# A change to a kernel

A Trainium2 kernel in Tile. Each change is traced through the code before it is run; then its result is given, and at the end why.

## The inputs

From the reference program:

~~~python
D_MODEL = 1024
BATCH = 1
SEQ = 256
DEPTH = 1
PLE_DIM = 256
GMLP_WIDTH = 1024
GMLP_GROUPS = 8
GMLP_CHUNK = 128
MOBA_HEADS = 8
MOBA_HEAD_DIM = 128
MOBA_WIDTH = MOBA_HEADS * MOBA_HEAD_DIM
MOBA_BLOCK = 256
MOBA_TOPK = 3
MOBA_QCHUNK = 32
REL_BUCKETS = 32
REL_MAX_DISTANCE = 1024
PEER_HEADS = 8
PEER_N_KEYS = 128
PEER_N_EXPERTS = PEER_N_KEYS * PEER_N_KEYS
PEER_TOPK = 16
PEER_KEY_DIM = 256
PEER_KEY_HALF = PEER_KEY_DIM // 2
PEER_TOK_CHUNK = 128
IN_WIDTHS = (GMLP_WIDTH, GMLP_WIDTH, MOBA_WIDTH, MOBA_WIDTH, MOBA_WIDTH, D_MODEL, D_MODEL)
IN_TOTAL = sum(IN_WIDTHS)
LN_EPS = 1e-5
NEG_INF = -1e30
_first_inputs = first_inputs
_narrow_inputs = first_inputs
DEPTH_2 = 2
N_MIXERS = 3
HEAD_DIM = 64
N_HEADS = D_MODEL // HEAD_DIM
D_FF = 4 * D_MODEL
ROPE_THETA = 10000.0
NORM_EPS = 1e-6
NEG_INF_2 = -1e30
NSA_KV_GROUPS = 4
NSA_CMP_LEN = 32
NSA_CMP_STRIDE = 16
NSA_CMP_HIDDEN = 4 * HEAD_DIM
NSA_SEL_LEN = 64
NSA_TOP_N = 16
NSA_WINDOW = 512
NSA_SEL_QBLOCK = 32
def setup_inputs(seed=0):
    out = dict(first_inputs(seed))
    for name, value in second_inputs(seed + 1).items():
        if name != "x":
            out[name + "_2"] = value
    for name, value in third_inputs(seed + 2).items():
        if name != "x":
            out[name + "_3"] = value
    return out
def setup_inputs(seed=0):
    import zlib
    import numpy as np
    out = dict(_drawn_inputs(seed))
    spreads = {}
    factors = {'norm_g_2': 8.0,
     'nsa_cmp_pos_2': 6.475,
     'fox_b_f_2': 3.433,
     'c_3': 3.462,
     'ada_w_3': 3.309,
     'ada_b_3': 8.0,
     'norm1_w_3': 8.0,
     'norm2_w_3': 8.0,
     'final_norm_w_3': 7.536,
     'm_w_in_3': 7.485,
     'm_i_bias_3': 24.396,
     'm_f_bias_3': 8.0,
     'm_conv_w_3': 8.0,
     'm_conv_b_3': 64.0,
     'm_norm_w_3': 8.0,
     'm_w_out_3': 7.55,
     'h_w_in_3': 6.355,
     'h_norm_w_3': 64.0,
     'h_w_out_3': 6.298,
     'ffn_w_gate_3': 6.019,
     'ffn_w_up_3': 5.619,
     'ffn_w_down_3': 5.657,
     'moe_router_3': 8.0,
     'moe_w_gate_3': 8.0,
     'moe_w_up_3': 7.524,
     'moe_w_down_3': 7.494}
    for name, (base, spread) in spreads.items():
        noise = np.random.default_rng([zlib.crc32(name.encode()), seed]).standard_normal(out[name].shape)
        drawn = base * np.exp(spread * noise) if base else spread * noise
        out[name] = jnp.asarray(drawn.astype(out[name].dtype))
    for name, factor in factors.items():
        out[name] = (out[name] * factor).astype(out[name].dtype)
    return out
~~~

## The kernel

This version passes the check below. Parts that the changes do not touch are left out, as marked.

~~~python
import math
from contextlib import ExitStack, contextmanager
from itertools import chain
import numpy as np
import concourse.bacc as bacc
import concourse.bass as bass
import concourse.tile as tile
from concourse import mybir
from concourse.bass_utils import run_bass_kernel_spmd
F32 = mybir.dt.float32
F32R = mybir.dt.float32r
I32 = mybir.dt.int32
U32 = mybir.dt.uint32
AF = mybir.ActivationFunctionType
OP = mybir.AluOpType
# ... lines 16 to 18 left out
T = 256
D = 1024
KT = D // 128
# ... lines 22 to 27 left out
ADDS = 4
LNV = 8
# ... lines 30 to 39 left out
        self.parts, self.at, self.n = [], {}, 0
# ... lines 41 to 45 left out
        self.at[name] = (self.n, a.shape[1])
# ... lines 47 to 104 left out
def prepare(**a):
# ... lines 106 to 161 left out
    vec.add("fnw", tcol(a["final_norm_w_3"]))
# ... lines 163 to 183 left out
class Core:
# ... lines 185 to 211 left out
    def V(self, n):
        o, k = self.vec_at[n]
        return self.vecs[:, o:o + k]
    def big(self, shape=None, dt=F32, nm="a"):
# ... lines 216 to 218 left out
            t = self.sm.tile([128, WCH], dt, tag="wide", bufs=self.wide, name=self.name(nm))
        if shape is None:
# ... lines 221 to 229 left out
    def phase(self, name, wide, kept=()):
        before = self.wide, self.sm, self.kept
        self.wide = wide
# ... lines 233 to 235 left out
        self.wide, self.sm, self.kept = before
    def small(self, shape, dt=F32, tag="s", bufs=2):
        pool = self.base if tag in BASE else self.kept.get(tag, self.sm)
        return pool.tile([128] + list(shape), dt, tag=tag, bufs=bufs, name=self.name(tag))
# ... lines 240 to 298 left out
    def add_sum(self, ps, col, x, first, last, ones="onesD", square=True):
        nc = self.nc
        n = x.shape[-1] // 128
        if square:
            sq = self.small([n * 128], tag="sqk", bufs=2)
            nc.scalar.activation(sq, x, AF.Square)
            x = sq
        for i in range(n):
            nc.tensor.matmul(ps[:, col + i:col + i + 1], x[:, i * 128:i * 128 + 128], self.C(ones)[:, :1],
                             start=first and i == 0, stop=last, skip_group_check=True)
# ... lines 309 to 320 left out
        self.nc.scalar.activation(self.small([1], tag="warm"), x, AF.Sqrt)
# ... lines 322 to 326 left out
    def rows_add(self, ps, x, first, last):
        self.nc.tensor.matmul(ps, self.C("onesD"), x, start=first, stop=last)
    def rstd_rows(self, sums, eps):
        return self.spread(self.ms_ps()[:, :T], self.rstd(sums[:, :2], eps))
# ... lines 331 to 335 left out
    def rms(self, x, sums, g, b=None, eps=1e-6):
        nc = self.nc
        r = self.rstd_rows(self.fold(sums), eps)
        hi, lo = self.big([KT, T], F32R, nm="nhi"), self.big([KT, T], F32R, nm="nlo")
        for k in range(KT):
            y = self.small([T], tag="yk", bufs=3)
            nc.vector.scalar_tensor_tensor(y, x[:, k], g[:, k:k + 1], r, op0=OP.mult, op1=OP.mult)
            if b is None:
# ... lines 344 to 348 left out
    def rms_whole(self, x, sums, g, b=None, eps=1e-6, out=None):
        nc = self.nc
        r = self.rstd_rows(self.fold(sums), eps)
        for k in range(KT):
            nc.vector.scalar_tensor_tensor(out[:, k], x[:, k], g[:, k:k + 1], r, op0=OP.mult, op1=OP.mult)
            if b is not None:
                nc.scalar.activation(out[:, k], out[:, k], AF.Identity, bias=b[:, k:k + 1])
        return out
    def layer_norm(self, r, mean, g, b, g_next=None):
        nc = self.nc
        sq = Squares(self, nc.vector)
# ... lines 360 to 364 left out
        if g_next is not None:
# ... lines 366 to 368 left out
        rs = self.rstd_rows(self.fold(sq), 1e-5)
        hi, lo = (self.big([KT, T], F32R, nm="lhi"), self.big([KT, T], F32R, nm="llo"))
        sq = Squares(self)
        for k in range(KT):
# ... lines 373 to 376 left out
            eng = nc.vector if k < LNV else nc.gpsimd
            eng.tensor_scalar(r[:, k], y, g[:, c], b[:, c], op0=OP.mult, op1=OP.add)
            if g_next is None:
# ... lines 380 to 385 left out
    def transpose(self, out, in_):
        self.nc.tensor.transpose(out, in_, self.C("ident"))
    def add_normed(self, x, src, gm, sq, g=None):
        nc = self.nc
        r = self.rstd_rows(self.fold(sq), 1e-6)
        rs = self.small([T], tag="rsb", bufs=1)
        nc.scalar.activation(rs, r, AF.Copy)
        nxt = Squares(self, None if g is not None else nc.vector)
        parts = (self.big([KT, T], F32R, nm="nhi"), self.big([KT, T], F32R, nm="nlo")) if g is not None else None
        for k in range(KT):
            m = self.small([T], tag="yk", bufs=3)
            nc.vector.scalar_tensor_tensor(m, src(k), gm[:, k:k + 1], rs, op0=OP.mult, op1=OP.mult)
            eng = nc.vector if k < ADDS else nc.gpsimd
            eng.tensor_tensor(x[:, k], x[:, k], m, op=OP.add)
            if g is not None:
                self.scaled(x, k, g, parts)
            if k % 2:
                nxt.add(x[:, k - 1:k + 1])
        return nxt, parts
    def scaled(self, x, k, g, parts):
        hi, lo = parts[0][:, k], parts[1][:, k]
        self.nc.scalar.activation(hi, x[:, k], AF.Copy, scale=g[:, k:k + 1])
        self.nc.vector.scalar_tensor_tensor(lo, x[:, k], g[:, k:k + 1], hi, op0=OP.mult, op1=OP.subtract)
    def fold(self, sq):
        ps = self.sums()
        n = len(sq.tiles)
        for i, t in enumerate(sq.tiles):
            for f in range(2):
                self.add_sum(ps, 0, t[:, f], i + f == 0, i == n - 1 and f == 1, square=False)
        return ps
    def inverse(self, sums, eps=1e-6):
        r = self.rstd(sums[:, :2], eps)
        col, row = self.small([2], tag="icol", bufs=1), self.small([T], tag="irow", bufs=1)
        self.nc.vector.tensor_copy(col, r)
        self.nc.scalar.activation(row, self.spread(self.ms_ps()[:, :T], r), AF.Copy)
        return col, row
    def accumulate(self, w, hid, ys, first, last, dts=range(8)):
        for dt in dts:
            cs = slice(dt * 128, dt * 128 + 128)
            self.mm3(ys[dt // 2][:, dt % 2], (w[0][:, cs], w[1][:, cs]), hid,
                     first and dt % 2 == 0, last, skip_group_check=True)
    def long_sum(self, n, hidden, srcs):
        ys = [self.ac_ps().rearrange("p (f t) -> p f t", f=2) for _ in range(4)]
        hs = {}
        for j in range(n + 1):
            if j < n:
                hs[j] = hidden(j)
            if j >= 1:
                i = j - 1
                w = self.wsplit(srcs[i], 2)
                h = hs.pop(i)
                dts = [range(8)] if i < n - 1 else [range(b, b + 1) for b in range(8)]
                for part in dts:
                    for f in range(2):
                        self.accumulate(w[f], (h[0][:, f], h[1][:, f]), ys, i == 0 and f == 0,
                                        i == n - 1 and f == 1, part)
        return ys
    def log_sigmoid(self, out, z):
        nc = self.nc
        nc.scalar.activation(out, z, AF.Abs)
        nc.scalar.activation(out, out, AF.Sigmoid)
        nc.scalar.activation(out, out, AF.Ln)
        nc.vector.scalar_tensor_tensor(out, z, 0.0, out, op0=OP.min, op1=OP.add)
class Squares:
    def __init__(self, c, eng=None):
        self.c, self.tiles, self.n, self.eng = c, [], 0, eng or c.nc.gpsimd
    def add(self, x):
        c = self.c
        if self.n == 3:
            sq = c.small([2, T], tag="sq2", bufs=3)
            for f in range(2):
                c.nc.scalar.activation(sq[:, f], x[:, f], AF.Square)
            self.tiles.append(sq)
            return
        sq = c.small([2, T], tag="sq2", bufs=3)
        c.nc.scalar.activation(sq, x, AF.Square)
        if self.n == 0:
            self.tiles.append(sq)
        else:
            self.eng.tensor_tensor(self.tiles[0], self.tiles[0], sq, op=OP.add)
# ... lines 466 to 477 stand in the diff
    with c.phase("peer", 0):
        return peer(c, x, hs, ada)
def mixers1(c, x):
    nc, d = c.nc, c.d
    alpha = 2.0 ** 0.25
    xT = d["xT"].rearrange("p (k t) -> p k t", k=KT)
    first = c.wsplit(d["w_va"][0], KT, [(x[:, h:h + 4], xT[:, h:h + 4]) for h in (0, 4)])
    xs = (c.big([KT, T], F32R, nm="xhi"), c.big([KT, T], F32R, nm="xlo"))
    for k in range(KT):
        c.split(x[:, k], xs[0][:, k], xs[1][:, k])
    def row(i, eng=nc.scalar):
        r = c.big([D], nm="row")
        src = d["rows"]
        eng.dma_start(r, bass.AP(tensor=src.tensor, offset=src.offset + i * D, ap=[[0, 128], [1, D]]))
        return r
    va = c.big([2, D], nm="va")
    for j in range(4):
        ps = c.tok_chunk(d["w_va"][j], xs, w=None if j else first)
        if j == 0:
            bva = row(0, nc.sync)
        if j == 2:
            c.load_constants()
        f = slice(j * 256, j * 256 + 256)
        nc.vector.tensor_tensor(va[:, :, f], ps, bva[:, None, f].to_broadcast([128, 2, 256]), op=OP.add)
        nc.scalar.activation(va[:, :, f], va[:, :, f], AF.Gelu)
    st = c.small([2, 16], tag="bn")
    for i in range(2):
        for j in range(2):
            nc.vector.bn_stats(st[:, i, j * 6:j * 6 + 6], va[:, i, j * 512:j * 512 + 512])
        nc.vector.bn_aggr(st[:, i, 12:14], st[:, i, 0:12].rearrange("p (a b) -> p a b", a=2))
    sc = c.small([2, 4], tag="bn2")
    nc.vector.tensor_scalar(sc[:, :, 0:1], st[:, :, 13:14], 1e-5, None, op0=OP.add)
    nc.scalar.activation(sc[:, :, 1:2], sc[:, :, 0:1], AF.Sqrt)
    nc.vector.reciprocal(sc[:, :, 2:3], sc[:, :, 1:2])
    nc.vector.tensor_tensor(sc[:, :, 3:4], sc[:, :, 0:1], sc[:, :, 2:3], op=OP.mult)
    nc.vector.tensor_tensor(sc[:, :, 3:4], sc[:, :, 3:4], sc[:, :, 2:3], op=OP.mult)
    nc.vector.tensor_scalar(sc[:, :, 3:4], sc[:, :, 3:4], -0.5, 1.5, op0=OP.mult, op1=OP.add)
    nc.vector.tensor_tensor(sc[:, :, 3:4], sc[:, :, 3:4], sc[:, :, 2:3], op=OP.mult)
    lg, lb = row(2), row(3)
    L = 383
    rows, low = c.big([8, 256], nm="relw"), c.small([L - 256], tag="bv", bufs=1)
    nc.gpsimd.memset(low, NEG)
    for h in range(0, 8, 2):
        ps = c.ms_ps().rearrange("p (h l) -> p h l", h=2)
        for i in range(2):
            nc.tensor.matmul(ps[:, i], c.V("rel_bias")[:32, h + i:h + i + 1].to_broadcast([32, 128]),
                             c.C("onehot")[:32, :], start=True, stop=True)
        nc.scalar.activation(rows[:, h:h + 2], ps, AF.Copy)
    scr = c.dr.tile([128, 8, L], F32, name="relb")
    nc.scalar.dma_start(scr[:, :, :256], rows)
    nc.scalar.dma_start(scr[:, :, 256:], low[:, None, :].to_broadcast([128, 8, L - 256]))
    for i in range(2):
        nc.vector.tensor_scalar(va[:, i], va[:, i], st[:, i, 12:13], sc[:, i, 3:4], op0=OP.subtract, op1=OP.mult)
        nc.vector.tensor_tensor(va[:, i], va[:, i], lg, op=OP.mult)
        nc.vector.tensor_tensor(va[:, i], va[:, i], lb, op=OP.add)
    u = c.big([KT, T], nm="u")
    for j in range(4):
        ps = c.lin_chunk(d["w_u"][j], xs)
        for f in range(2):
            g = 2 * j + f
            nc.scalar.activation(u[:, g], ps[:, f], AF.Gelu, bias=c.V("b_u")[:, g:g + 1])
    ws = c.big([8, 128], nm="ws")
    nc.scalar.dma_start(ws, d["gm_ws"].rearrange("p (g t) -> p g t", g=8))
    nc.gpsimd.affine_select(out=ws, in_=ws, pattern=[[0, 8], [1, 128]], base=0, channel_multiplier=-1,
                            compare_op=OP.is_ge, fill=0.0)
    bs = c.big([8, 128], nm="bs")
    src = d["gm_bs"]
    nc.scalar.dma_start(bs, bass.AP(tensor=src.tensor, offset=src.offset, ap=[[0, 128], [128, 8], [1, 128]]))
    a = (c.big([KT, T], F32R, nm="ahi"), c.big([KT, T], F32R, nm="alo"))
    for g in range(8):
        ps = c.ms_ps()[:, :256].rearrange("p (n t) -> p n t", n=2)
        for n in range(2):
            nc.tensor.matmul(ps[:, n], va[:, n, g * 128:g * 128 + 128], ws[:, g], start=True, stop=True)
        s = c.small([2, 128], tag="sg")
        nc.vector.tensor_tensor(s, ps, bs[:, g:g + 1, :].to_broadcast([128, 2, 128]), op=OP.add)
        s = s.rearrange("p n t -> p (n t)")
        nc.vector.tensor_tensor(u[:, g], u[:, g], s, op=OP.mult)
        c.split(u[:, g], a[0][:, g], a[1][:, g])
    q, k = c.big([KT, T], nm="q"), c.big([KT, T], nm="k")
    for j in range(4):
        ps = c.lin_chunk(d["w_q"][j], xs)
        for f in range(2):
            h = 2 * j + f
            nc.vector.tensor_scalar(q[:, h], ps[:, f], c.V("b_q")[:, h:h + 1], 128.0 ** -0.5, op0=OP.add, op1=OP.mult)
        ps = c.lin_chunk(d["w_k"][j], xs)
        for f in range(2):
            h = 2 * j + f
            nc.vector.tensor_scalar(k[:, h], ps[:, f], c.V("b_k")[:, h:h + 1], None, op0=OP.add)
# ... lines 566 to 613 left out
    for j in range(4):
        parts = []
        for gate, proj, src in (("ga", "pa", a), ("gb", "pb", o)):
            ps = c.lin_chunk(d["w_" + gate][j], xs)
            sg = c.small([2, 256], tag="sgm", bufs=3)
            for f in range(2):
                g = 2 * j + f
                nc.scalar.activation(sg[:, f], ps[:, f], AF.Sigmoid, bias=c.V("b_" + gate)[:, g:g + 1])
# ... lines 622 to 636 left out
    return c.layer_norm(x, mean, c.V("ln1_g"), c.V("ln1_b"))[1]
# ... lines 638 to 648 left out
def route(c, tt, tops, topi, eT, gT):
# ... lines 650 to 658 left out
    for dst, src, eng in ((cand, ts, nc.vector), (code, ti, nc.gpsimd)):
        for i in range(8):
            o, n = OFFS[i], ROWS[i]
            eng.tensor_tensor(dst[:, :, o:o + n], src[:, :, 1, :n],
                              src[:, :, 0, i:i + 1].to_broadcast([128, 8, n]), op=OP.add)
        o = OFFS[8]
        eng.tensor_tensor(dst[:, :, o:], src[:, :, 0, 8:16], src[:, :, 1, 0:1].to_broadcast([128, 8, 8]), op=OP.add)
# ... lines 666 to 704 left out
def peer(c, h, hs, ada):
# ... lines 706 to 724 left out
    return c.layer_norm(h, mean, c.V("ln2_g"), c.V("ln2_b"), c.V("ng00"))
# ... lines 726 to 771 left out
def embed(c, h, hs, ex):
# ... lines 773 to 779 left out
    for j in range(4):
# ... lines 781 to 792 left out
        for f in range(2):
            g = 2 * j + f
            nc.scalar.activation(sg[:, f], pg[:, f], AF.Sigmoid, bias=c.V("ple_b_gate")[:, g:g + 1])
# ... lines 796 to 869 left out
def squared_relu(c, x, sq, hs, l, g=None):
    nc, d = c.nc, c.d
    ps0, inv = [], []
    def evac(ps):
# ... lines 874 to 877 left out
        nc.scalar.activation(s, r, AF.Square)
# ... lines 879 to 881 left out
    def hidden(j):
        ps = c.lin_chunk(d[f"up{l}"][j], hs)
        if j == 0:
            inv.append(c.inverse(c.fold(sq)))
# ... lines 886 to 890 left out
    return c.add_normed(x, lambda k: ys[k // 2][:, k % 2], c.V(f"ng{l}3"), squares, g)
# ... lines 892 to 916 left out
def nsa(c, x, sq, hs):
# ... lines 918 to 928 left out
    col, row = c.inverse(c.fold(sq))
# ... lines 930 to 939 left out
    cpos = c.V("cpos").rearrange("p (v h l) -> p v h l", v=2, h=2)
    w2 = c.V("cw2").rearrange("p (v f e) -> p v f e", v=2, f=2)
    def compress():
        for kv, (src, eng) in enumerate(((kc, nc.vector), (vc, nc.gpsimd))):
            for g in range(4):
                rows = HALF[g % 2]
                for lh in range(2):
                    s_ = src[rows, g // 2, lh * 16:lh * 16 + 240].rearrange("p (c l) -> p l c", l=16)
                    eng.tensor_tensor(win[HALF[lh], kv, :, g * 15:g * 15 + 15], s_,
# ... lines 949 to 1106 left out
    return out_proj(c, d["nsa_out"], o, x, c.V("ng01"), c.V("ng02"))
def fox(c, x, sq, hs):
# ... lines 1109 to 1115 left out
    col, row = c.inverse(c.fold(sq))
# ... lines 1117 to 1187 left out
    return out_proj(c, d["fox_out"], o, x, c.V("ng11"), c.V("ng12"))
def block2(c, x, sq, hs):
    with c.phase("nsa", 8):
        sq, hs = nsa(c, x, sq, hs)
    with c.phase("mlp0", 8):
        sq, hs = squared_relu(c, x, sq, hs, 0, c.V("ng10"))
    with c.phase("fox", 8):
        sq, hs = fox(c, x, sq, hs)
    with c.phase("mlp1", 8):
        return squared_relu(c, x, sq, hs, 1)[0]
class Modulation:
    def __init__(self, c, mod):
        self.c, self.mod, self.at = c, mod, 0
# ... lines 1201 to 1207 left out
    def step(self):
# ... lines 1209 to 1214 left out
        for i in range(2):
            o = 2 * q + i
            nc.vector.scalar_tensor_tensor(w[:, i], w[:, i], 1.0, self.cond, op0=OP.mult, op1=OP.mult,
                                           accum_out=self.mod[:, l, o:o + 1])
        if q == 23:
            nc.vector.tensor_tensor(self.mod[:, l], self.mod[:, l], c.V(f"ada_b{l}"), op=OP.add)
def modulated(c, x, sums, w, scale, shift, out=None):
# ... lines 1222 to 1224 left out
    if out is None:
        return c.rms(x, sums, g, shift)
    return c.rms_whole(x, sums, g, shift, out=out)
def mlstm(c, x, sums, mod):
    nc, d = c.nc, c.d
    causal = c.C("causal")
    hs = modulated(c, x, sums, c.V("n1w0"), mod[:, 0, 8:16], mod[:, 0, 0:8])
# ... lines 1232 to 1234 left out
    cw = c.V("conv_w").rearrange("p (a b) -> p a b", a=8)
    for j in range(4):
# ... lines 1237 to 1241 left out
        for f in range(2):
            ct = 2 * j + f
            nc.vector.tensor_scalar(y[:, f], pad[:, f, 0:T], cw[:, ct, 0:1], c.V("conv_b")[:, ct:ct + 1],
# ... lines 1245 to 1276 left out
    hd = Heads(c, og, c.V("m_nw"))
# ... lines 1278 to 1281 left out
        nc.gpsimd.tensor_scalar(rr[:, 0:128], c.C("after"), lf[:, 0, h:h + 1], None, op0=OP.mult)
        nc.scalar.activation(rr[:, 128:256], c.C("one"), AF.Copy, scale=lf[:, 1, h:h + 1])
        nc.gpsimd.tensor_scalar(rr[:, 256:384], c.C("after"), lf[:, 1, h:h + 1], None, op0=OP.mult)
# ... lines 1285 to 1338 left out
    return hd.out(x, d["m_out"], mod[:, 0, 16:24])
class Heads:
# ... lines 1341 to 1345 left out
    def take(self, h, po):
        c = self.c
        sq = c.small([T], tag="sqk", bufs=2)
        c.nc.scalar.activation(sq, po, AF.Square)
# ... lines 1350 to 1365 left out
def gated_out(c, x, op, src, mgate, each=None):
    nc = c.nc
    squares = Squares(c)
    for j in range(4):
        ps = c.lin_chunk(src[j], op, apart=j == 3)
        if j and each is not None:
# ... lines 1372 to 1376 left out
    if each is not None:
# ... lines 1378 to 1387 left out
def swiglu(c, x, sums, mod):
    nc, d = c.nc, c.d
    hs = modulated(c, x, sums, c.V("n2w0"), mod[:, 0, 32:40], mod[:, 0, 24:32])
    ys = c.long_sum(11, lambda j: gated_hidden(c, d["ffn_gu"], j, hs), d["ffn_d"])
    return add_gated(c, x, ys, mod[:, 0, 40:48])
def gated_hidden(c, src, j, hs, gate=None):
    nc = c.nc
    h = (c.small([2, T], F32R, tag="hhi"), c.small([2, T], F32R, tag="hlo"))
    for i in range(2):
# ... lines 1397 to 1400 left out
        if gate is not None:
# ... lines 1402 to 1404 left out
def hgrn(c, x, sums, mod):
# ... lines 1406 to 1410 left out
    hs = modulated(c, x, sums, c.V("n1w1"), mod[:, 1, 8:16], mod[:, 1, 0:8])
# ... lines 1412 to 1500 left out
    hd = Heads(c, g, c.V("h_nw"))
    sq = {}
# ... lines 1503 to 1515 left out
    route = Router(c, x, mod)
    return route.finish(hd.out(x, d["h_out"], mod[:, 1, 16:24], route.add))
class Router:
    def __init__(self, c, x, mod):
        self.c, self.x = c, x
        nc = c.nc
        shift, scale = mod[:, 1, 24:32], mod[:, 1, 32:40]
        self.g = c.small([KT], tag="mg")
        nc.vector.scalar_tensor_tensor(self.g, scale, 1.0, c.V("n2w1"), op0=OP.add, op1=OP.mult)
        self.rw = c.V("router").rearrange("p (k e) -> p k e", k=KT)
        self.xg = c.hn.tile([128, KT, T], F32, tag="hn", bufs=2, name=c.name("xg"))
        self.xt = c.big([2, D], nm="xt")
        self.row = c.small([D], tag="shift", bufs=1)
        for b in range(2):
            ps = c.spread(c.ac_ps(), shift[:, 4 * b:4 * b + 4])
            nc.scalar.activation(self.row[:, b * 512:b * 512 + 512], ps, AF.Copy)
        ps = c.ac_ps()[:, :8]
        for k in range(KT):
            nc.tensor.matmul(ps, shift[:, k:k + 1].to_broadcast([128, 128]), self.rw[:, k], start=k == 0, stop=k == KT - 1)
        self.bias = c.small([8], tag="rbias", bufs=1)
        nc.vector.tensor_copy(self.bias, ps)
        self.lg = c.mm_ps()[:8, :T]
    def add(self, j):
        c, nc = self.c, self.c.nc
        for k in (2 * j, 2 * j + 1):
            nc.scalar.activation(self.xg[:, k], self.x[:, k], AF.Copy, scale=self.g[:, k:k + 1])
        ps = c.ac_ps().rearrange("p (a b) -> p a b", a=2)
        for f in range(2):
            k = 2 * j + f
            nc.tensor.matmul(self.lg, self.rw[:, k], self.xg[:, k], start=k == 0, stop=k == KT - 1)
            for tt in range(2):
                c.transpose(ps[:, tt, f * 128:f * 128 + 128], self.xg[:, k, tt * 128:tt * 128 + 128])
        nc.scalar.activation(self.xt[:, :, j * 256:j * 256 + 256], ps, AF.Copy)
    def finish(self, sq):
        c, nc = self.c, self.c.nc
        r = c.rstd(c.fold(sq)[:, :2], 1e-6)
        lt = c.small([T], tag="lt", bufs=1)
        nc.scalar.activation(lt[:8], self.lg, AF.Copy)
        pt = c.ac_ps()[:, :16].rearrange("p (a e) -> p a e", a=2)
        lg = c.small([2, 8], tag="lg", bufs=1)
        for tt in range(2):
            nc.tensor.transpose(pt[:, tt], lt[:8, tt * 128:tt * 128 + 128], c.C("ident")[:8, :8])
        for tt in range(2):
            nc.vector.scalar_tensor_tensor(lg[:, tt], pt[:, tt], r[:, tt:tt + 1], self.bias, op0=OP.mult, op1=OP.add)
        found = places(c, lg)
        parts = (c.big([2, D], F32R, nm="xhi"), c.big([2, D], F32R, nm="xlo"))
        for tt in range(2):
            for a in range(0, D, 512):
                w = slice(a, a + 512)
                t = self.xt[:, tt, w]
                nc.vector.scalar_tensor_tensor(t, t, r[:, tt:tt + 1], self.row[:, w], op0=OP.mult, op1=OP.add)
                c.split(t, parts[0][:, tt, w], parts[1][:, tt, w])
        return parts, found
def places(c, lg):
    nc = c.nc
    top, tf, mk = (c.hold([2, 8], t) for t in ("top", "tf", "mk"))
    ti = c.hold([2, 8], "ti", U32)
    oh = c.hold([2, 2, 8], "oh")
    for tt in range(2):
        nc.vector.max(top[:, tt], lg[:, tt])
        nc.vector.max_index(ti[:, tt], top[:, tt], lg[:, tt])
    nc.vector.tensor_copy(tf, ti)
    nc.vector.tensor_tensor(oh, c.C("iota")[:, None, None, :8].to_broadcast([128, 2, 2, 8]),
                            tf[:, :, 0:2, None].to_broadcast([128, 2, 2, 8]), op=OP.is_equal)
    nc.vector.tensor_tensor(mk, oh[:, :, 0], oh[:, :, 1], op=OP.add)
    ps = c.ms_ps()[:, :32]
    both = mk.rearrange("p a e -> p (a e)")
    nc.tensor.matmul(ps[:, 0:16], c.C("upto"), both, start=True, stop=False, skip_group_check=True)
    nc.tensor.matmul(ps[:, 8:16], c.C("one"), mk[:, 0], start=False, stop=True, skip_group_check=True)
    slot, gt = (c.hold([2, 8], t) for t in ("slot", "gt"))
    nc.vector.tensor_tensor(slot, mk, ps[:, 0:16].rearrange("p (a e) -> p a e", a=2), op=OP.mult)
    nc.vector.tensor_scalar(slot, slot, -1.0, None, op0=OP.add)
    w = c.hold([2, 4], "w")
    nc.vector.tensor_tensor(w[:, :, 1:2], top[:, :, 1:2], top[:, :, 0:1], op=OP.subtract)
    nc.scalar.activation(w[:, :, 1:2], w[:, :, 1:2], AF.Exp)
    nc.vector.tensor_scalar(w[:, :, 2:3], w[:, :, 1:2], 1.0, None, op0=OP.add)
    nc.vector.reciprocal(w[:, :, 0:1], w[:, :, 2:3])
    nc.vector.tensor_tensor(w[:, :, 1:2], w[:, :, 1:2], w[:, :, 0:1], op=OP.mult)
    nc.vector.tensor_tensor(oh, oh, w[:, :, 0:2, None].to_broadcast([128, 2, 2, 8]), op=OP.mult)
    nc.vector.tensor_tensor(gt, oh[:, :, 0], oh[:, :, 1], op=OP.add)
    ps = c.ms_ps()[:, :8]
    for tt in range(2):
        nc.tensor.matmul(ps, c.C("one"), mk[:, tt], start=tt == 0, stop=tt == 1)
    most = c.hold([1], "most")
    nc.vector.tensor_reduce(most, ps, axis=AX.X, op=OP.max)
    mosti = c.hold([1], "mosti", I32)
    nc.vector.tensor_copy(mosti, most)
    return slot, gt, mosti
def moe(c, x, xt, found, mod):
# ... lines 1605 to 1617 stand in the diff
    if first:
        io = c.small([128], tag="iota2", bufs=1)
        nc.vector.tensor_scalar(io, iota, float(first), None, op0=OP.add)
        iota = io
    mm = nc.tensor.matmul
    def gather(pr):
        pm = c.small([2, 2, 128], F32R, tag="pm")
        for i in range(2):
            for tt in range(2):
                nc.vector.tensor_scalar(pm[:, tt, i], iota, slot[:, tt, 2 * pr + i:2 * pr + i + 1], None, op0=OP.is_equal)
        xe = tuple(c.big([KT, 2, 128], F32R, nm="xe") for _ in range(2))
        for k in range(KT):
            ps = c.ac_ps().rearrange("p (a n) -> p a n", a=2)
            cs = slice(k * 128, k * 128 + 128)
            for b in range(2):
                for tt in range(2):
                    mm(ps[:, b], xt[b][:, tt, cs], pm[:, tt].rearrange("p a n -> p (a n)"),
                       start=tt == 0, stop=tt == 1)
            nc.scalar.activation(xe[0][:, k], ps[:, 0].rearrange("p (a n) -> p a n", a=2), AF.Copy)
            nc.vector.tensor_copy(xe[1][:, k], ps[:, 1].rearrange("p (a n) -> p a n", a=2))
        return [[t[:, :, i] for t in xe] for i in range(2)]
    def back(e):
        sp = c.ac_ps()[:, :T]
        for tt in range(2):
            pg = c.small([128], tag="pg")
            nc.vector.tensor_scalar(pg, iota, slot[:, tt, e:e + 1], gt[:, tt, e:e + 1], op0=OP.is_equal, op1=OP.mult)
            c.transpose(sp[:, tt * 128:tt * 128 + 128], pg)
        s = (c.small([T], F32R, tag="shi"), c.small([T], F32R, tag="slo"))
        c.split(sp, s[0], s[1])
        return s
    def gate_up(e, j, xe):
        n = 512 if j < 5 else 256
        ps = c.mm_ps()[:, :n]
        for u in range(n // 256):
            ks = WCH // n
            w = c.wsplit(d["moe_gu"][e, 2 * j + u], ks)
            for k in range(ks):
                kk = u * ks + k
                mm(ps, xe[0][:, kk], w[k][0], start=kk == 0, stop=False)
                mm(ps, xe[1][:, kk], w[k][0], start=False, stop=False)
                mm(ps, xe[0][:, kk], w[k][1], start=False, stop=kk == KT - 1)
        m = n // 2
        h = c.small([256], tag="eh", bufs=3)[:, :m]
        nc.scalar.activation(h, ps[:, :m], AF.Silu)
        nc.vector.tensor_tensor(h, h, ps[:, m:], op=OP.mult)
        return h
    def turn(j, h, hT):
        m = h.shape[-1] // 128
        tp = c.ac_ps()[:, :m * 128]
        for i in range(m):
            c.transpose(tp[:, i * 128:i * 128 + 128], h[:, i * 128:i * 128 + 128])
        c.split(tp.rearrange("p (a n) -> p a n", n=128), hT[0][:, 2 * j:2 * j + m], hT[1][:, 2 * j:2 * j + m])
    def down(e, j, hT, half):
        m = 2 if j < 5 else 1
        w = c.wsplit(d["moe_d"][e, :, 2 * j * D:(2 * j + m) * D], m)
        for i in range(m):
            f = 2 * j + i
            for b in range(2):
                cs = slice(b * 512, b * 512 + 512)
                mm(half[b], hT[0][:, f], w[i][0][:, cs], start=f == 0, stop=False)
                mm(half[b], hT[1][:, f], w[i][0][:, cs], start=False, stop=False)
                mm(half[b], hT[0][:, f], w[i][1][:, cs], start=False, stop=f == 10)
    def scatter(ye, S, sq=None):
        for b in range(4):
            ps = c.ac_ps().rearrange("p (f t) -> p f t", f=2)
            for f in range(2):
                k = 2 * b + f
                cs = slice(k * 128, k * 128 + 128)
                c.mm3(ps[:, f], (ye[0][:, cs], ye[1][:, cs]), S, True, True)
            for f in range(2):
                k = 2 * b + f
                nc.vector.scalar_tensor_tensor(x[:, k], ps[:, f], mgate[:, k:k + 1], x[:, k], op0=OP.mult, op1=OP.add)
# ... lines 1690 to 1695 stand in the diff
        hs = {}
        for j in range(6):
            hs[j] = gate_up(e, j, xe)
            if j:
                turn(j - 1, hs.pop(j - 1), hT)
            if j == 2 and late:
                scatter(*late.pop())
            if j == 4:
                S = back(e)
        half = [c.ms_ps(), c.ms_ps()]
        for j in range(6):
            down(e, j, hT, half)
            if j == 0:
                turn(5, hs.pop(5), hT)
            if j == 2 and not todo and e < 7:
                todo = gather(e // 2 + 1)
        ye = (c.small([D], F32R, tag="yhi", bufs=1), c.small([D], F32R, tag="ylo", bufs=1))
        for b in range(2):
            cs = slice(b * 512, b * 512 + 512)
            c.split(half[b], ye[0][:, cs], ye[1][:, cs])
        late.append((ye, S))
    scatter(*late.pop(), sq)
def block3(c, x, sums, mod, out):
    with c.phase("mlstm", 9):
        sums = mlstm(c, x, sums, mod)
    with c.phase("ffn", 8):
        sums = swiglu(c, x, sums, mod)
    with c.phase("hgrn", 10):
        xt, found = hgrn(c, x, sums, mod)
    with c.phase("moe", 4):
        sq = moe(c, x, xt, found, mod)
        r = c.rstd_rows(c.fold(sq), 1e-6)
        for k in range(KT):
            c.nc.vector.scalar_tensor_tensor(x[:, k], x[:, k], c.V("fnw")[:, k:k + 1], r, op0=OP.mult, op1=OP.mult)
            if k % 2:
                c.nc.sync.dma_start(out[:, (k - 1) * T:(k + 1) * T], x[:, k - 1:k + 1].rearrange("p k t -> p (k t)"))
def build(nc, tc, dram, vec_at, out):
    with ExitStack() as ctx:
        c = Core(tc, ctx, dram, vec_at)
        x = c.keep.tile([128, KT, T], F32, name="x")
        mod = c.keep.tile([128, 2, 48], F32, name="mod")
        ada = Modulation(c, mod)
        sums, hs = block1(c, x, ada)
        sums = block2(c, x, sums, hs)
        block3(c, x, sums, mod, out)
def kernel(x, p, w_in, b_in, gmlp_ln_g, gmlp_ln_b, gmlp_w_s, gmlp_b_s, w_proj_a, w_proj_b, w_out,
           ln1_g, ln1_b, rel_bias, peer_w_q, peer_sub_keys, peer_u, peer_v, ple_w_proj, ple_w_gate,
           ple_b_gate, ln2_g, ln2_b, norm_g_2, mlp_w_up_2, mlp_w_down_2, nsa_w_in_2, nsa_cmp_pos_2,
           nsa_cmp_w1_2, nsa_cmp_w2_2, nsa_w_out_2, fox_w_in_2, fox_b_f_2, fox_w_out_2, swa_w_in_2,
           swa_b_in_2, swa_sinks_2, swa_w_out_2, swa_b_out_2, c_3, ada_w_3, ada_b_3, norm1_w_3,
           norm2_w_3, final_norm_w_3, m_w_in_3, m_i_bias_3, m_f_bias_3, m_conv_w_3, m_conv_b_3,
           m_norm_w_3, m_w_out_3, h_w_in_3, h_lb_logits_3, h_norm_w_3, h_w_out_3, ffn_w_gate_3,
           ffn_w_up_3, ffn_w_down_3, moe_router_3, moe_w_gate_3, moe_w_up_3, moe_w_down_3):
    arrays, vec_at = prepare(**{k: v for k, v in locals().items()})
    nc = bacc.Bacc("TRN2", target_bir_lowering=False, num_devices=1, dynamic_dma_scratch_size=4096)
    dram = {k: nc.dram_tensor("in_" + k, v.shape, mybir.dt.from_np(v.dtype), kind="ExternalInput").ap()
            for k, v in arrays.items()}
    out = nc.dram_tensor("out_y", (128, KT * T), F32, kind="ExternalOutput").ap()
    with tile.TileContext(nc) as tc:
        build(nc, tc, dram, vec_at, out)
    if not nc.is_finalized():
        nc.finalize()
    r = run_bass_kernel_spmd(nc, [{"in_" + k: v for k, v in arrays.items()}], core_ids=[0])
    y = np.asarray(r.results[0]["out_y"]).reshape(128, KT, T)
    return np.ascontiguousarray(y.transpose(2, 1, 0)).reshape(1, T, D)
~~~

## The check

Each version is built for the chip and then run in the instruction-level simulator with its race detector on. The run must end, and the outputs must be finite and agree with the reference within bounds. A version can fail by a data race, a semaphore race, a deadlock, NaN or inf, wrong values, a read of memory that it has not written, or a refusal by the build. The simulator fills memory that was never written with NaN and refuses most reads of bytes that still belong to an earlier tile. Tile gives a tile its slot at its first write; tiles of one tag take their slots in the order in which the code first writes them, while other ready work may be reordered; a deadlock over slots is found when the kernel is built.

## Change 1, to the kernel above

~~~diff
--- before.py
+++ after.py
@@ -466,12 +466,6 @@
         if self.n == 2:
             c.warm_sqrt(sq[:, 0, :1])
         self.n += 1
-    def again(self, x):
-        a, b = self.tiles
-        for j in range(4):
-            self.c.nc.scalar.activation(b if j else a, x[:, 2 * j:2 * j + 2], AF.Square)
-            if j in (1, 2):
-                self.eng.tensor_tensor(a, a, b, op=OP.add)
 def block1(c, x, ada):
     with c.phase("mix1", 9):
         hs = mixers1(c, x)
@@ -1605,13 +1599,13 @@
     nc, d = c.nc, c.d
     slot, gt, mosti = found
     sq = Squares(c, nc.vector)
-    experts_of(c, x, mod, xt, slot, gt, 0, sq)
-    n = nc.values_load(mosti[0:1, 0:1], min_val=0, max_val=T)
-    with c.tc.If(n > 128):
-        experts_of(c, x, mod, xt, slot, gt, 128)
-        sq.again(x)
+    def crowded():
+        n = nc.values_load(mosti[0:1, 0:1], min_val=0, max_val=T)
+        with c.tc.If(n > 128):
+            experts_of(c, x, mod, xt, slot, gt, 128)
+    experts_of(c, x, mod, xt, slot, gt, 0, sq, crowded)
     return sq
-def experts_of(c, x, mod, xt, slot, gt, first, sq=None):
+def experts_of(c, x, mod, xt, slot, gt, first, sq=None, between=None):
     nc, d = c.nc, c.d
     iota = c.C("iota")
     mgate = mod[:, 1, 40:48]
@@ -1690,6 +1684,8 @@
             if sq is not None:
                 sq.add(x[:, 2 * b:2 * b + 2])
     todo, late = gather(0), []
+    if between is not None:
+        between()
     for e in range(8):
         xe = todo.pop(0)
         hT = tuple(c.small([11, 128], F32R, tag=t) for t in ("ehi", "elo"))
~~~

### Trace

1. The diff, in order.
   - Hunk 1 removes `Squares.again`, which wrote `tiles[0]` and `tiles[1]` (tag "sq2") from x.
   - Hunk 2, in `moe`, moves `values_load(mosti[0:1, 0:1])` and the `If(n > 128)` into `crowded()`, drops `sq.again(x)`, and passes `crowded` to the first `experts_of`.
   - Hunk 2 also gives `experts_of` a parameter `between=None`.
   - Hunk 3 calls `between()` after `todo, late = gather(0), []` and before `for e in range(8)`. Tags of the "moe" phase written at that point: "pm", and "wide" through `c.big(..., nm="xe")`.

2. Hunk 1: does anything still call `again`? The only printed call was `sq.again(x)` in `moe`, removed in the same diff. What `again` did was recompute the squares of x after the crowded experts had changed x. So the question becomes whether the squares now see the final x, which step 4 follows.

3. Hunk 2, names. `crowded` closes over `nc, c, x, mod, xt, slot, gt, mosti`, all bound in `moe` before the call. `mosti` is written by `nc.vector.tensor_copy(mosti, most)` in `places`, in the hgrn phase, and comes from `c.hold`; the old code also read it in the moe phase, only later. Its producer still precedes the load in program order, and Tile derives the wait from the tile access. The bounds are the same: `min_val=0, max_val=T`. The inner call passes neither `sq` nor `between`, so both are None and there is no recursion.

4. Values of x and of the squares. Each scatter does `x = ps * mgate + x`, which reads and writes x only. `xt`, the experts' input, is a separate split made in `Router.finish`, so running slots 128..255 first does not feed changed x into any gather. The sum is the same eight plus eight contributions in another order; only fp32 rounding differs.
   Squares: `scatter(*late.pop(), sq)` runs for e = 7 of the outer call. For b = 0 it updates x[:, 0:2] and then `sq.add(x[:, 0:2])`; b = 3 does columns 6 and 7. Nothing writes x after that until `fold`. With the If earlier in the stream, each square includes crowded and main contributions alike, so the missing recomputation loses nothing.

5. "sq2" slots. First add: tile 0, kept in `tiles`. Second and third: one tile each, added into tile 0 on Vector. Fourth: `self.n == 3`, a tile kept as `tiles[1]`. Three buffers, two kept at the end; the fourth takes a slot freed by the second. The inner run has `sq=None` and takes none of them.

6. The iota. The inner call makes `iota2` (bufs=1) and rebinds its local `iota`; the outer closures keep `c.C("iota")`. Since `between()` is a separate call frame, the outer `back` still compares against 0..127. This matters because outer `back(e)` now runs after the inner rebinding, and it is unaffected.

7. "wide" slots, the main suspicion: does holding the outer xe over the inner run exhaust them? `c.phase("moe", 4)` gives four slots. One xe is KT*2*128 = 2048 fp32 = 8 KiB per partition. Outer `gather(0)` first-writes two. Their last reads are in `gate_up(1, 5, xe)` of the outer loop, after the If. Inner `gather(0)` first-writes two more: four of four.
   Inner e = 0: `todo.pop(0)`, no new xe. Inner e = 1: gate_up j = 0..5 finishes reading the inner pair; in the down loop at j = 2, `not todo and e < 7` holds and `gather(1)` needs two slots. The inner pair's readers, gate_up of e = 0 and 1, are all earlier in program order and need nothing from gather(1), so both slots come free. The same holds at e = 3 and 5 for gather(2) and gather(3). At e = 7 no gather runs. After the If, the outer loop's gather(1) at e = 1 finds the inner pairs finished. So xe alone fits, with a peak of exactly four.

8. What remains is whether `c.wsplit` also draws on "wide". If it did, the first inner `gate_up` would need a slot while the outer pair waits for code behind the If, and the build would find a deadlock. The body of `wsplit` and most of `big` are left out. Printed hints point both ways: `big(self, shape=None, ...)` has an unshaped form of WCH elements, and the "ffn" phase is given 8 although its printed lines name no other wide tile. Against that, with four slots and two held by xe, weights sharing the tag would have had at most two slots all along. No printed line makes `wsplit` take a wide slot, so this stays an open risk, not a finding.

9. `xt` itself: does it occupy moe's wide slots? It is made in the "hgrn" phase and read in "moe"; the phase restores `self.sm` on exit, and `xt` was already read across that boundary by both expert runs. It was held through the whole outer run before, so its footprint does not change here.

10. Other tags live at `between()`. "pm" (two buffers): the outer pm's last read is the gather's matmuls, complete before the inner needs a second turn. "ehi"/"elo", "yhi"/"ylo" (bufs=1), "shi"/"slo", "eh", "pg": none has been written by the outer call yet, and the inner run ends with `scatter(*late.pop(), sq)`, so nothing pends across the If's end.

11. PSUM. The outer gather's `c.ac_ps()` tiles are evacuated by `activation` and `tensor_copy` into xe; no accumulation group is open when the If starts. Inner `half` from `c.ms_ps()` is evacuated by the splits of its own expert. The groups set start and stop as before, and the Trainium skill says a group opens by clearing written bits with its first matmul, which `start=tt == 0` and `start=f == 0` still do.

12. The branch. Whether taken or not, x and xe must be ordered across it. The old code also had producers of x before and readers after the If. Among the new carriers across it are the two outer xe tiles, written by Scalar and Vector before it and read by TensorE after it. Tile tracks these tiles and generates every semaphore, and the block is scheduled as one unit, so no hand-written wait is lost with the moved block.

13. Weighing. Values, squares, names, PSUM and small tags close. The riskiest new access is the outer xe held over the crowded run; `c.phase("moe", 4)` covers two outer and two inner tiles exactly, and the inner refill at down j == 2 comes after its pair's last read. The remaining danger is a deadlock at build if weight splits share the tag, which no printed line establishes. The forecast is a pass, with that deadlock as the main alternative.

Verdict before the run: it passes the check (chance of passing: 62 in 100).

### Result

The version deadlocked.

~~~text
DeadlockException: Deadlock detected!
Tile xe_3724_26278 (needed by I-26270, BassTileConditionalBlock from kernel.py::1604) is waiting for a slot of tag 'wide' of pool 'moe' (bufs=4); only 2 of that tag's slots are held (by xe_3712_26198, xe_3713_26199), but this control-flow block can't start until as many are free as its body uses.
If the tiles on a line above must be live at the same time, raise bufs= for their tag or give some of them another tag.
  line 1750, in kernel: with tile.TileContext(nc) as tc:
~~~

## Trying a fix

The message says that the conditional block cannot start: its tile xe_3724_26278 needs tag 'wide' of pool 'moe' (bufs=4), of which xe_3712_26198 and xe_3713_26199 hold two. Those are the pair of the outer `gather(0)`, which hunk 3 puts before `between()`; their readers, `gate_up` of outer e = 0 and 1, stand behind the block. The body makes four pairs of xe and turns over four slots, while two are free. Step 7 counted slots as if the body's tiles could take them one by one, but the block needs them free at its start. A repair has to leave no wide tile live across the block. Calling `between()` before the outer gather does so, whatever count a larger `c.phase("moe", 4)` would make the body claim.

~~~diff
--- before.py
+++ after.py
@@ -1684,7 +1684,7 @@
             if sq is not None:
                 sq.add(x[:, 2 * b:2 * b + 2])
-    todo, late = gather(0), []
     if between is not None:
         between()
+    todo, late = gather(0), []
     for e in range(8):
         xe = todo.pop(0)
~~~

At the block no xe, pm or expert tile of the outer call has been written, so all four wide slots can come free, and the outer gather takes its pair after the body. Nothing is added to the space. The crowded experts still precede the final scatter, so the squares see the final x. The new risk is that the block is now the first user of the pool 'moe', whose bytes likely served earlier phases, and that left-out tiles remain live across it. A pass is expected. Chance of passing: 85 in 100.

The patched version passed the check.

The pass confirms that the block can start once the outer gather stands behind it. The patch cures the fault for the check and keeps the crowded run first, without `again`; the patched version was not run on a chip. It gives up only the outer gather's place ahead of the block. "A repair has to leave no wide tile live" is too strong: the message also offers more `bufs` or another tag, both untried. The forecast's "likely" on earlier phases' bytes guesses at left-out lines.

## Why change 1 failed

The deciding rule comes from the message: a control-flow block starts only when as many slots of a tag are free as the tiles first written in its body use, so a tile held outside and read only behind the block can close a cycle. Before the change, the If stood after the first `experts_of`, when every outer `xe` had been read and all the slots could come free.

On a chip. The build stops while the instructions are being ordered, so no program exists and nothing reaches a chip.

The trace in hindsight. Step 7 went wrong. It found the right tag, holders and readers, then counted slots as if the inner run were straight-line code: "So xe alone fits, with a peak of exactly four". It assumed, unchecked, that a block's body may take slots one by one as they come free. Step 12 stated that "the block is scheduled as one unit" but drew from this only that no wait is lost. Applied to step 7's own list of gathers, it sets two free slots against a body that fits into two only by recycling them.

Step 8 sought the deadlock in `wsplit`; the message lists only two `xe` as holders, so no weight tile held a slot; whether weights add to the body's demand is not printed. Step 13 repeats step 7's error. Steps 4 to 6 hold against the printed lines.

To carry over. When a Tile `If` stands at a point where earlier tiles are still to be read after it, compare, tag by tag, the slots free at the block's entry with the slots that the tiles first written in its body use; all of those must be free before it starts, and an argument that the body recycles its tiles does not show that fewer will do.
